# A change to a kernel

A Trainium2 kernel in raw Bass. Each change is traced through the code before it is run; then its result is given, and at the end why.

## The inputs

From the reference program:

~~~python
D_MODEL = 1024
BATCH = 1
SEQ = 1024
DEPTH = 2
D_MIX = D_MODEL
DN_HEADS = 4
DN_DK = 128
DN_DV = 128
DN_CONV = 4
DN_CHUNK = 64
DN_WIDTH = DN_HEADS * DN_DV
DN_KEY_WIDTH = DN_HEADS * DN_DK
GLA_HEADS = 4
GLA_DK = 64
GLA_DV = 128
GLA_GATE_RANK = 16
GLA_TAU = 16.0
GLA_CHUNK = 16
GLA_WIDTH = GLA_HEADS * GLA_DV
GLA_KEY_WIDTH = GLA_HEADS * GLA_DK
IN_SIZES = (DN_KEY_WIDTH, DN_KEY_WIDTH, DN_WIDTH,
            DN_WIDTH,
            DN_HEADS, DN_HEADS,
            GLA_KEY_WIDTH, GLA_KEY_WIDTH, GLA_WIDTH,
            GLA_WIDTH,
            GLA_GATE_RANK)
D_IN_PROJ = 3 * 512 + 512 + 4 + 4 + 256 + 256 + 512 + 512 + 16
DEEPNORM_ALPHA = (2.0 * DEPTH) ** 0.25
DEEPNORM_BETA = (8.0 * DEPTH) ** -0.25
NORM_EPS = 1e-6
GRID_W = 64
N_HEADS = 16
HEAD_DIM = D_MODEL // N_HEADS
NA_ROWS = 8
NA_COLS = 16
NA_QCOLS = NA_COLS
NA_KCOLS = 2 * NA_COLS
GQA_KV_HEADS = 4
GQA_GROUP = N_HEADS // GQA_KV_HEADS
Q_BLOCK = 128
ROPE_THETA = 10000.0
N_GROUPS = 4
TOP_K = 2
def setup_inputs(seed=0):
    out = dict(first_inputs(seed))
    for name, value in second_inputs(seed + 1).items():
        if name != "x":
            out[name + "_2"] = value
    return out
def setup_inputs(seed=0):
    import zlib
    import numpy as np
    out = dict(_drawn_inputs(seed))
    spreads = {}
    factors = {'gla_gate_b': 3.873,
     'dn_norm_g': 7.421,
     'gla_norm_g': 6.919,
     'ada_b_2': 4.082,
     'na_rpb_2': 8.0,
     'gqa_q_norm_2': 33.707,
     'gqa_k_norm_2': 28.215,
     'moe_b_group_2': 8.0,
     'moe_b_expert_2': 6.409}
    for name, (base, spread) in spreads.items():
        noise = np.random.default_rng([zlib.crc32(name.encode()), seed]).standard_normal(out[name].shape)
        drawn = base * np.exp(spread * noise) if base else spread * noise
        out[name] = __import__('jax').numpy.asarray(drawn.astype(out[name].dtype))
    for name, factor in factors.items():
        out[name] = (out[name] * factor).astype(out[name].dtype)
    return out
~~~

## The kernel

This version passes the check below. Parts that the changes do not touch are left out, as marked.

~~~python
import numpy as np
import concourse.bass as bass
from concourse import mybir
F32 = mybir.dt.float32
I32 = mybir.dt.int32
U32 = mybir.dt.uint32
ALU = mybir.AluOpType
ACT = mybir.ActivationFunctionType
AX = mybir.AxisListType
P = 128
SEQ = 1024
D = 1024
NT = SEQ // P
NK = D // P
HALF = 512
DEPTH = 2
ALPHA = (2.0 * DEPTH) ** 0.25
NEG = -1e30
DN_HEADS, GLA_HEADS, DN_DK, GLA_DK, GLA_DV, RANK = 4, 4, 128, 64, 128, 16
# ... lines 20 to 22 left out
C_GQ = C_A + DN_HEADS
C_GK = C_GQ + GLA_HEADS * GLA_DK
C_GV = C_GK + GLA_HEADS * GLA_DK
C_GZ = C_GV + GLA_HEADS * GLA_DV
# ... lines 27 to 55 left out
    return t
class Places:
    pass
# ... lines 59 to 65 stand in the diff
class Steps:
    def __init__(self, engine, semaphore):
        self.engine, self.semaphore, self.count = engine, semaphore, 0
# ... lines 69 to 72 left out
def make_memory(nc):
    def sb(name, shape, dt=F32):
        return nc.alloc_sbuf_tensor("sb_" + name, shape, dt)
    m = Places()
    m.sem = {name: nc.alloc_semaphore(name) for name in SEMAPHORES}
    numbers = [s.num for s in m.sem.values()]
# ... lines 79 to 84 left out
    m.ps = nc.alloc_psum_tensor("ps", [P, 8, HALF], F32)
# ... lines 86 to 88 left out
    m.mixT = sb("mixT", [P, NK, SEQ])
    m.work = sb("work", [P, 20 * SEQ])
    return m
def ident(m, n=P):
    return m.const[0:n, K_IDENT:K_IDENT + n]
def ones(m, rows=P):
    return m.const[0:rows, K_ONES:K_ONES + P]
def banks(m, b, rows=P):
    return m.ps[0:rows, b:b + 2, :].rearrange("p b n -> p (b n)")
def chunks(ap):
    return ap.rearrange("p (c n) -> p c n", n=P)
def spread(ap, n):
# ... lines 101 to 115 stand in the diff
def more_memory(nc, m):
    def sb(name, shape, dt=F32):
        return nc.alloc_sbuf_tensor("sb_" + name, shape, dt)
    m.rows = sb("rows", [36, SEQ])
# ... lines 120 to 126 left out
    m.cols, m.cols2 = sb("cols", [P, 64]), sb("cols2", [P, 64])
    m.stats, m.moments = sb("stats", [P, 2, 2, 6]), sb("moments", [P, NT, 2])
    m.mods = nc.dram_tensor("scratch_mods", [DEPTH, 6 * D], F32, kind="Internal").ap()
    m.gates, m.dest = sb("gates", [P, NT, TOP_K]), sb("dest", [P, TOP_K, NT], I32)
    m.overflow, m.slots = sb("overflow", [P, OVERFLOW + 1], I32), sb("slots", [P, N_BLOCKS], I32)
    m.index = sb("index", [P, 2], I32)
    m.h_dram = nc.dram_tensor("scratch_h", [SEQ, D], F32, kind="Internal").ap()
# ... lines 134 to 140 stand in the diff
        @block.vector
        def _(dve):
            dve.memset(m.one[:], 1.0)
            dve.memset(m.eps6[:], 1e-6)
            dve.memset(m.eps5[:], 1e-5)
    end_stage(nc, m)
DELTA, GATED = "delta", "gated"
JOBS = [DELTA] * DN_HEADS + [GATED] * (GLA_HEADS // 2)
DELTA_PIECES = (("k0", 6), ("k1", 7), ("q0", 6), ("q1", 7), ("v0", 6), ("v1", 7), ("z0", 6), ("z1", 6),
                ("sum_k0", 7), ("sum_k1", 7), ("sum_q0", 7), ("sum_q1", 7), ("kk0", 7), ("kk1", 7),
                ("v_tok0", 7), ("v_tok1", 7), ("k_tok0", 7), ("k_tok1", 7), ("qk0", 7), ("qk1", 7))
# ... lines 152 to 157 stand in the diff
        for name, bank in DELTA_PIECES if kind == DELTA else GATED_PIECES:
            place[job, name] = bank, used[bank]
            used[bank] += 1
    return place
def advance(work, n):
# ... lines 163 to 169 stand in the diff
    return [ap[:, half * HALF:(half + 1) * HALF] for half in range(2)]
def hybrid_buffers(m):
    b = Places()
    unit = [m.work[:, n * SEQ:(n + 1) * SEQ] for n in range(20)]
    unit += [m.x_tok[:, n, :] for n in range(NT)] + [m.mixT[:, 4 + n, :] for n in range(4)]
    b.w = [unit[n].rearrange("p (k n) -> p k n", k=NK) for n in (0, 1, 2, 3, 7, 9)]
    b.LT, b.k_beta, b.v_beta = unit[4:7]
    b.attnT, b.k_decay, b.qg, b.zT = unit[7:9], unit[9:11], unit[11:13], unit[13:15]
    b.X, b.XT, b.BT, b.T1 = unit[15], unit[16], unit[17:19], unit[19]
    b.wT, b.u, b.vn = b.BT[0], b.T1, b.X
# ... lines 180 to 185 stand in the diff
    b.gate_e, b.gate_pos = unit[20], unit[21]
    b.g_q, b.g_k, b.g_B = (unit[22], unit[13]), (unit[23], unit[18]), (unit[11], unit[19])
    b.g_z = (unit[24], unit[25]), (unit[14], unit[15])
    b.g_v = (unit[26], unit[27]), (unit[16], unit[17])
# ... lines 190 to 193 left out
    b.g_root = (unit[30], unit[20]), (unit[4], unit[5])
    b.c_dec, b.e_last = [m.cols[:, 8 * n:8 * n + 8] for n in range(2)], [m.cols[:, 16 + 8 * n:24 + 8 * n] for n in range(2)]
    b.c_bg = m.cols2[:, 0:32].rearrange("p (h c) -> p h c", h=4)
# ... lines 197 to 205 stand in the diff
POOL_SLOTS = {DELTA: {2: "difference", 3: "least", 5: "beta", 6: "upper"}, GATED: {}, None: {}}
def hybrid_stage(nc, m, l, a):
    s, b, place = m.sem, hybrid_buffers(m), piece_places()
# ... lines 209 to 211 left out
    columns_turned, out_loaded, columns_ready = s["signal_11"], s["signal_12"], s["signal_13"]
    w_loaded = [s[f"loaded_{x}"] for x in "abcde"] + [s["prefetched"]]
    G_loaded, beta_loaded = s["signal_14"], s["signal_15"]
    filled, freed = {6: s["signal_16"], 7: s["signal_17"]}, {6: s["signal_18"], 7: s["signal_19"]}
    convolved, silued, squared, rooted, normed = (s[f"signal_{n}"] for n in range(20, 25))
# ... lines 217 to 220 left out
    s_done, ws_ready, vn_ready, s_ready, o_ready, o_copied = (s[f"signal_{n}"] for n in range(42, 48))
    o_squared, n_summed, n_read, n_root, mixed = (s[f"signal_{n}"] for n in range(48, 53))
    gate_abs, gate_exp, gate_sum, least_e, exp_ready, q_ready, k_ready, a_ready, a_taken, attn_clear = (
# ... lines 224 to 229 stand in the diff
    norms_before = [min(job, DN_HEADS) + 2 * max(job - DN_HEADS, 0) for job in range(len(JOBS) + 1)]
    def kind_after(job):
        return JOBS[job + 1] if job + 1 < len(JOBS) else None
    def wait_filled(engine, job, name):
        bank, n = place[job, name]
        engine.wait_ge(filled[bank], n + 1)
        return m.ps[:, bank, :], freed[bank]
    def wait_freed(engine, job, name):
        bank, n = place[job, name]
        engine.wait_ge(freed[bank], n + 1)
# ... lines 240 to 243 left out
    with nc.Block() as block:
        @block.sync
        def _(sp):
# ... lines 247 to 253 left out
            def wait_piece(job, name):
                bank, n = place[job, name]
                sp.wait_ge(filled[bank], n + 1)
# ... lines 257 to 269 left out
            sp.wait_ge(dve_small, 3)
            sp.dma_start(g_dram[0:4, :], m.rows[32:36, :]).then_inc(rows_stored, 16)
# ... lines 272 to 277 stand in the diff
                    for i, name in enumerate(("k1", "q1", "v1", "z1")):
                        wait_piece(before, name)
# ... lines 280 to 282 left out
                else:
                    pair = job - DN_HEADS
                    columns = (C_GK + pair * P, C_GQ + pair * P, C_GZ + pair * 2 * P, C_GZ + pair * 2 * P + P,
                               C_GV + pair * 2 * P, C_GV + pair * 2 * P + P)
                    names = ("k1", "q1", "v1", "z1") if pair == 0 else ("k1", "q1", "zA1", "zB1", "vA1", "vB1")
                    for i, name in enumerate(names):
                        wait_piece(before, name)
                        load_weight(i, columns[i])
                    if pair == 0:
# ... lines 292 to 302 stand in the diff
            sp.wait_ge(x_back, 16 * NT)
            sp.wait_ge(out_loaded, 16 * (NK // 2))
        @block.tensor
        def _(pe):
            def take_bank(job, name):
                bank, n = place[job, name]
                if n:
                    pe.wait_ge(freed[bank], n)
                return bank
            def project(job, name, i, half):
                bank = take_bank(job, f"{name}{half}")
                if half == 0:
                    pe.wait_ge(w_loaded[i], 16 * (job + 1))
                for k in range(NK):
                    last = pe.matmul(m.ps[:, bank, :], b.w[i][:, k, :], m.xT[:, k, half * HALF:(half + 1) * HALF],
                                     start=(k == 0), stop=(k == NK - 1))
                    if k == NK - 1:
                        last.then_inc(filled[bank], 1)
                    yield
            def sum_squares(job, name, src, half, count):
                bank = take_bank(job, f"sum_{name}{half}")
                pe.wait_ge(squared, count)
                pe.matmul(m.ps[:, bank, :], ones(m), halves(src)[half], start=True, stop=True).then_inc(filled[bank], 1)
            def products(job, name, half, left, right, count):
                bank = take_bank(job, f"{name}{half}")
# ... lines 328 to 331 left out
                last.then_inc(filled[bank], 1)
            def turn(job, name, half, src, ready, count):
                bank = take_bank(job, f"{name}{half}")
# ... lines 335 to 338 left out
                last.then_inc(filled[bank], 1)
# ... lines 340 to 386 left out
            def gated_prologue(job):
                pair = job - DN_HEADS
                for half in range(2):
                    bank = take_bank(job, f"gate{half}")
                    pe.matmul(m.ps[:, bank, :], m.gate_w2[64:80, pair * P:(pair + 1) * P],
                              b.rT[:, half * HALF:(half + 1) * HALF], start=True, stop=True).then_inc(filled[bank], 1)
# ... lines 393 to 396 left out
                for i, name in ((4, "vA"), (5, "vB")):
                    for half in range(2):
                        bank = take_bank(job, f"{name}{half}")
                        if half == 0:
                            pe.wait_ge(w_loaded[i], 16 * (pair + 1))
                        for n in range(4 * NK):
                            t, k = half * 4 + n // NK, n % NK
                            last = pe.matmul(m.ps[:, bank, n // NK * P:(n // NK + 1) * P], m.xT[:, k, t * P:(t + 1) * P],
                                             b.w[i][:, k, :], start=(k == 0), stop=(k == NK - 1))
                            if n == 4 * NK - 1:
# ... lines 407 to 415 stand in the diff
                for n, src in enumerate([b.root] if JOBS[job] == DELTA else b.g_root[job - DN_HEADS]):
                    pe.wait_ge(o_squared, first + n + 1)
# ... lines 418 to 420 left out
            def delta_body(j, work):
# ... lines 422 to 471 left out
                for c in range(NT):
# ... lines 473 to 485 left out
                        last.then_inc(o_ready, 1)
                    advance(work, in_b)
# ... lines 488 to 494 stand in the diff
                for name in ("k0", "k1", "q0", "q1"):
                    wait_freed(pe, j, name)
                for i in range(n_levels + 1):
# ... lines 498 to 500 left out
                    for half in range(2):
# ... lines 502 to 508 left out
                        for c in range(4):
                            at = slice(half * HALF + c * P, half * HALF + (c + 1) * P)
                            for head in range(2):
                                rows = slice(64 * head, 64 * head + 64)
                                q_at, k_at = (q, k) if i == 0 else (b.qs[(i - 1) % 2], b.E[(i - 1) % 2])
# ... lines 514 to 529 stand in the diff
                for c in range(NT):
                    at = slice(c * P, (c + 1) * P)
                    if c < NT - 1:
                        if c >= 2:
                            pe.wait_ge(g_done, NT * g + c)
                        for head in range(2):
                            rows = slice(64 * head, 64 * head + 64)
# ... lines 537 to 540 left out
                    for head in range(2):
                        rows = slice(64 * head, 64 * head + 64)
                        pe.matmul(m.ps[:, 4 * head + c // 4, c % 4 * P:(c % 4 + 1) * P], b.S[rows, c % 2, :],
                                  b.g_qg[rows, at], start=True, stop=False)
                    for head in range(2):
                        last = pe.matmul(m.ps[:, 4 * head + c // 4, c % 4 * P:(c % 4 + 1) * P], v[head][:, at],
# ... lines 547 to 554 stand in the diff
                if n >= 6:
                    pe.wait_ge(copied_x[n % 2], (n - 6) // 2 + 1)
                for k in range(4):
# ... lines 558 to 570 left out
            pe.transpose(m.ps[:, 2, 0:52], b.params, ident(m, 52)).then_inc(params_turned, 1)
# ... lines 572 to 578 left out
            last.then_inc(columns_turned, 1)
# ... lines 580 to 585 left out
        def _(act):
            def silu_gate(j):
                for z in [b.zT[j % 2]] if JOBS[j] == DELTA else b.g_z[j - DN_HEADS]:
                    act.activation(z, z, ACT.Silu).then_inc(z_silued, 1)
            def evict(job, name, dst):
                src, free = wait_filled(act, job, name)
                act.copy(dst, src).then_inc(free, 1)
            def delta_prologue(j):
# ... lines 594 to 601 left out
                act.activation(b.decay, b.decay, ACT.Exp).then_inc(decayed, 1)
# ... lines 603 to 608 left out
                for n, x in enumerate((b.kT, b.qT)):
                    act.wait_ge(convolved, 3 * j + n + 1)
                    act.activation(x, x, ACT.Silu).then_inc(silued, 1)
                for n, (x, r) in enumerate(((b.kT, b.root_k), (b.qT, b.root_q))):
                    act.wait_ge(silued, 3 * j + n + 1)
# ... lines 614 to 617 left out
                for n, (name, r) in enumerate((("sum_k", b.root_k), ("sum_q", b.root_q))):
                    for half in range(2):
                        src, free = wait_filled(act, j, f"{name}{half}")
                        act.activation(halves(r)[half], src, ACT.Ln, bias=m.eps6[:]).then_inc(free, 1)
# ... lines 622 to 625 left out
                act.activation(b.vT, b.vT, ACT.Silu).then_inc(silued, 1)
# ... lines 627 to 631 left out
            def gated_prologue(j):
# ... lines 633 to 637 left out
                act.activation(b.gate_e, b.gate_e, ACT.Ln, bias=m.one[:]).then_inc(gate_exp, 1)
# ... lines 639 to 641 left out
                for half in range(2):
                    src, free = wait_filled(act, j, f"q{half}")
                    act.mul(halves(b.g_q[g])[half], src, GLA_DK ** -0.5).then_inc(free, 1)
                    yield f"q{half}"
                for x, dst in (("zA", b.g_z[g][0]), ("zB", b.g_z[g][1]), ("vA", b.g_v[g][0]), ("vB", b.g_v[g][1])):
# ... lines 647 to 655 stand in the diff
                for n, r in enumerate([b.root] if JOBS[job] == DELTA else b.g_root[job - DN_HEADS]):
                    act.wait_ge(n_summed, first + n + 1)
                    act.activation(r, banks(m, 2 + 2 * n), ACT.Ln, bias=m.eps6[:], scale=1.0 / P).then_inc(n_read, 1)
# ... lines 659 to 663 left out
            def delta_body(j, work):
                slot = ACT_SLOTS[kind_after(j)]
                act.wait_ge(first_turned, j + 1)
                act.copy(b.X, banks(m, 4)).then_inc(x_first, 1)
                for n in range(1, n_levels):
                    for half in range(2):
                        act.wait_ge(t_ready, 2 * (last_level * j + n - 1) + half + 1)
                        act.copy(halves(b.T1)[half], m.ps[:, half, :]).then_inc(t_copied, 1)
                    if n > 1:
                        act.wait_ge(x_turned, (last_level - 1) * j + n - 1)
                        act.copy(b.XT, banks(m, 4)).then_inc(xt_ready, 1)
# ... lines 675 to 681 left out
                act.copy(b.wT, banks(m, 0)).then_inc(w_copied, 1)
                until(work, slot.get("u"))
                for c in range(NT):
                    until(work, slot.get(f"a{c}"))
                    if c % 4 == 3:
                        act.wait_ge(o_ready, 2 * j + c // 4 + 1)
                        act.copy(halves(b.oT)[c // 4], m.ps[:, c // 4, :]).then_inc(o_copied, 1)
                act.wait_ge(o_copied, 2 * (j + 1))
                act.activation(b.root, b.oT, ACT.Square).then_inc(o_squared, 1)
# ... lines 691 to 801 left out
        def _(dve):
# ... lines 803 to 814 left out
            def delta_prologue(j):
# ... lines 816 to 832 left out
                for half in range(2):
                    src, free = wait_filled(dve, j, f"kk{half}")
# ... lines 835 to 1015 left out
    for dst, src in rows:
# ... lines 1017 to 1021 left out
def out_stage(nc, m, ln_g, ln_b, eps, gate=None, modulate=None, store=None, x_store=None, background=None):
    s = m.sem
    unit = [m.work[:, n * SEQ:(n + 1) * SEQ] for n in range(20)]
# ... lines 1025 to 1029 left out
    with nc.Block() as block:
        @block.sync
        def _(sp):
            if gate is not None:
                load_rows(sp, [(gate_row, gate)], gate_loaded)
            load_rows(sp, [(g_row, ln_g), (b_row, ln_b)], rows_loaded)
            if modulate is not None:
                load_rows(sp, [(scale_row, modulate[1]), (shift_row, modulate[0])], shift_loaded)
            if background is not None:
                background(sp)
            if store is not None:
                for t in range(NT):
                    sp.wait_ge(h_done, t + 1)
                    sp.dma_start(store[t * P:(t + 1) * P, :], h[t % 2]).then_inc(h_stored, 16)
                    sp.wait_ge(h_stored, 16 * (t + 1))
        @block.tensor
        def _(pe):
            def turn(t):
# ... lines 1048 to 1050 left out
                src = h[t % 2] if modulate is not None else m.x_tok[:, t, :]
# ... lines 1052 to 1069 left out
        def _(act):
# ... lines 1071 to 1076 left out
            for t in range(NT):
                root = m.cols[:, t:t + 1]
                act.wait_ge(var_ready, t + 1)
                act.activation(root, m.moments[:, t, 1:2], ACT.Ln, bias=eps[:]).then_inc(ln_ready, 1)
                act.wait_ge(ln_ready, t + 1)
                act.activation(root, root, ACT.Exp, scale=-0.5).then_inc(root_ready, 1)
# ... lines 1083 to 1091 left out
        def _(dve):
            dve.memset(unit[14], 0.0).then_inc(s["dve_done"], 1)
# ... lines 1094 to 1097 left out
            for t in range(NT):
# ... lines 1099 to 1118 left out
                dve.scalar_tensor_tensor(x, x, m.cols[:, t:t + 1], b_row, ALU.mult, ALU.add).then_inc(x_done, 1)
                if modulate is not None:
                    if t == 0:
                        dve.wait_ge(shift_loaded, 32)
                    if t >= 2:
                        dve.wait_ge(turned, 2 * (t - 1))
                        if store is not None:
                            dve.wait_ge(h_stored, 16 * (t - 1))
                    dve.wait_ge(x_done, t + 1)
                    dve.scalar_tensor_tensor(h[t % 2], scale_row, 1.0, x, ALU.add, ALU.mult).then_inc(scaled, 1)
                    dve.wait_ge(scaled, t + 1)
# ... lines 1130 to 1184 stand in the diff
def relative_bias(sp, m, a):
    s = m.sem
    rows = m.work[0:120, 14 * SEQ:14 * SEQ + 2 * P].rearrange("p (j n) -> p j n", j=2)
    table = a["na_rpb_2"][0].rearrange("h r c -> (h r) c").rearrange("(j p) c -> p j c", p=120)
    sp.wait_ge(s["dve_done"], 1)
    sp.dma_start(rows[:, :, 48:48 + 31], table).then_inc(s["loaded_c"], 16)
    sp.wait_ge(s["loaded_c"], 16)
    with sp.Fori(0, GRID) as i:
        dst = m.bias_dram[bass.ds((GRID - 1) - i, 1), :, :]
        sp.dma_start(dst.rearrange("a (j p) k -> p (a j) k", p=120),
                     rows[:, :, bass.ds(i, GRID)]).then_inc(s["stored"], 16)
    sp.wait_ge(s["stored"], 16 * GRID)
def clear_overflow(sp, m):
    s = m.sem
    sp.wait_ge(s["dve_done"], 1)
    y_blocks = m.y_dram.rearrange("(p b) d -> p b d", p=P)
    for b in range(N_EXPERTS, N_BLOCKS):
        sp.dma_start(y_blocks[:, b, :], m.work[:, 14 * SEQ:15 * SEQ]).then_inc(s["stored"], 16)
    sp.wait_ge(s["stored"], 16 * OVERFLOW)
NA_STEPS = NT * (D // P)
PIECES = 6
def neighbourhood_window(t):
    return min(max(2 * t - 4, 0), 8), 9 if 2 <= t <= 5 else 8
def neighbourhood_stage(nc, m, a):
    s = m.sem
# ... lines 1210 to 1216 left out
    at = [9 * SEQ]
# ... lines 1218 to 1233 left out
    with nc.Block() as block:
# ... lines 1235 to 1259 left out
        def _(pe):
            def project(pair):
                for j in range(PIECES):
                    piece, bank = PIECES * pair + j, 6 + j % 2
# ... lines 1264 to 1285 left out
            def scores(i):
                pair, t = divmod(i, NT)
                first, rows = neighbourhood_window(t)
# ... lines 1289 to 1323 left out
            def weigh(i):
                pair, t = divmod(i, NT)
                first, rows = neighbourhood_window(t)
# ... lines 1327 to 1354 left out
        def _(act):
            def evict(piece):
# ... lines 1357 to 1359 left out
                src = m.ps[:, 6 + j % 2, :]
# ... lines 1361 to 1450 left out
KV_HEADS, GROUP = 4, 4
# ... lines 1452 to 1468 left out
    at = [0]
# ... lines 1470 to 1487 left out
    root = m.cols2[:, 32:32 + half_tiles * n_norm]
# ... lines 1489 to 1493 left out
        def _(sp):
            def load_weights(g):
                for dst, col, n in ((slice(0, 4 * HD), g * 4 * HD, 4 * HD), (slice(4 * HD, 5 * HD), g * HD + D, HD),
                                    (slice(5 * HD, 6 * HD), g * HD + (D + KV_HEADS * HD), HD)):
                    load_columns(sp, w[:, :, dst], a["gqa_w_qkv_2"][0], col, n, loaded)
            load_weights(0)
            sp.dma_start(gain_q, a["gqa_q_norm_2"][0].partition_broadcast(P)).then_inc(tables, 16)
            sp.dma_start(gain_k, a["gqa_k_norm_2"][0].partition_broadcast(P)).then_inc(tables, 16)
            sp.dma_start(rope, a["rope"].rearrange("(t p) n -> p t n", p=P)).then_inc(tables, 16)
            for g in range(1, KV_HEADS):
                sp.wait_ge(projected, GQA_PIECES * (g - 1) + NT)
                load_weights(g)
            sp.wait_ge(projected, GQA_PIECES * (KV_HEADS - 1) + NT)
            load_out_weights(sp, m, a["gqa_w_o_2"][0], s["stored"])
            sp.wait_ge(s["stored"], 16 * (NK // 2))
# ... lines 1509 to 1724 left out
N_GROUPS, PER_GROUP, N_EXPERTS, D_EXPERT, TOP_K = 4, 8, 32, 512, 2
# ... lines 1726 to 1728 left out
def route_stage(nc, m, a, l):
    s = m.sem
    NL = N_GROUPS + N_EXPERTS
    base = 8 * SEQ
    at = [base]
# ... lines 1734 to 1740 left out
    w, bias, logits = take(NK, NL), take(NL), take(NT, NL)
# ... lines 1742 to 1747 left out
    counts, more, ends, starts = (take(N_EXPERTS) for _ in range(4))
# ... lines 1749 to 1754 left out
    summed, hot_ready, ranked, exp_in, exp_out, dest_ready, table_clear = (s[f"signal_{n}"] for n in range(7))
    with nc.Block() as block:
        @block.sync
        def _(sp):
            sp.dma_start(w[:, :, 0:N_GROUPS], a["moe_w_group_2"][l].rearrange("(k p) n -> p k n", p=P)).then_inc(
                s["loaded_a"], 16)
            sp.dma_start(w[:, :, N_GROUPS:NL], a["moe_w_expert_2"][l].rearrange("(k p) n -> p k n", p=P)).then_inc(
                s["loaded_a"], 16)
            sp.dma_start(bias[:, 0:N_GROUPS], a["moe_b_group_2"][l].partition_broadcast(P)).then_inc(s["loaded_b"], 16)
            sp.dma_start(bias[:, N_GROUPS:NL], a["moe_b_expert_2"][l].partition_broadcast(P)).then_inc(s["loaded_b"], 16)
            for dst, src in ((first_expert.gate[0], a["moe_w_gate_2"]), (first_expert.up[0], a["moe_w_up_2"])):
                sp.dma_start(dst, src[l, 0].rearrange("(k p) n -> p k n", p=P)).then_inc(s["loaded_d"], 16)
            sp.wait_ge(s["loaded_d"], 32)
            sp.wait_ge(s["loaded_b"], 32)
            sp.wait_ge(s["pool_step"], 1)
            sp.dma_start(m.slot_token.rearrange("(p b) o -> p (b o)", p=P), table_zero).then_inc(table_clear, 16)
            sp.wait_ge(table_clear, 16)
            sp.wait_ge(m.pool_dma[l]["scattered"], 16 * TOP_K * NT)
            sp.dma_start(m.slots[:], m.slot_token.rearrange("(p b) o -> p (b o)", p=P)).then_inc(s["loaded_c"], 16)
            sp.wait_ge(s["loaded_c"], 16)
        @block.tensor
        def _(pe):
            pe.wait_ge(s["loaded_a"], 32)
            for t in range(NT):
                for k in range(NK):
                    last = pe.matmul(m.ps[:, 0, t * NL:(t + 1) * NL], m.xT[:, k, t * P:(t + 1) * P], w[:, k, :],
                                     start=(k == 0), stop=(k == NK - 1))
            last.then_inc(summed, 1)
            pe.wait_ge(hot_ready, 1)
            for t in range(NT):
                out = m.ps[:, 1, t * N_EXPERTS:(t + 1) * N_EXPERTS]
                for b in range(t):
                    pe.matmul(out, ones(m), both[:, b, :], start=(b == 0), stop=False)
                pe.matmul(out, m.const[:, K_STRICT:K_STRICT + P], both[:, t, :], start=(t == 0), stop=True)
            for b in range(NT):
                last = pe.matmul(m.ps[:, 2, 0:N_EXPERTS], ones(m), both[:, b, :], start=(b == 0), stop=(b == NT - 1))
            last.then_inc(ranked, 1)
        @block.scalar
        def _(act):
            for n in range(2):
                act.wait_ge(exp_in, n + 1)
                dst = tmp8[:, :, 0:N_GROUPS] if n == 0 else e2[:, :, 0:1]
                act.activation(dst, dst, ACT.Exp).then_inc(exp_out, 1)
        @block.gpsimd
        def _(pool):
            pool.memset(table_zero, 0).then_inc(s["pool_step"], 1)
            pool.iota(tokens, pattern=[[P, NT]], base=0, channel_multiplier=1).then_inc(s["pool_step"], 1)
            pool.wait_ge(s["pool_step"], 2)
            pool.wait_ge(table_clear, 16)
            pool.wait_ge(dest_ready, 1)
            for t in range(NT):
                for c in range(TOP_K):
                    pool.indirect_dma_start(
                        m.slot_token, bass.IndirectOffsetOnAxis(m.dest[:, c, t:t + 1], 0),
                        tokens[:, t:t + 1], None).then_inc(m.pool_dma[l]["scattered"], 16)
# ... lines 1810 to 1885 left out
    mix, xT, work = (t.rearrange("p a n -> p (a n)") for t in (m.mixT[:], m.xT[:], m.work[:].unsqueeze(1)))
# ... lines 1887 to 1911 left out
    x_turned, x_copied, up_ready, silued, multiplied, h_turned, h_copied, y_ready, y_copied = (
        s[f"signal_{n}"] for n in range(9))
    stored = (s["stored"], s["prefetched"])
# ... lines 1915 to 1956 left out
    def _(act):
        def copy_x(n):
            act.wait_ge(x_turned, n + 1)
            act.copy(b.x_turned[n % 2][:, 0:HALF], m.ps[:, 0, :]).then_inc(x_copied, 1)
        copy_x(0)
        for n in range(n_blocks):
            act.wait_ge(up_ready, 2 * n + 1)
            act.activation(b.act[n % 2], m.ps[:, 2, :], ACT.Silu).then_inc(silued, 1)
            if n + 1 < n_blocks:
                copy_x(n + 1)
            act.wait_ge(h_turned, n + 1)
            act.copy(b.act_turned[n % 2], m.ps[:, 4, :]).then_inc(h_copied, 1)
            act.wait_ge(y_ready, 2 * n + 2)
            if n >= 2:
                act.wait_ge(stored[n % 2], 16 * (n // 2))
            act.copy(b.y[n % 2][:, HALF:D], m.ps[:, 6, :]).then_inc(y_copied, 1)
    @block.vector
    def _(dve):
        def copy_x(n):
            dve.wait_ge(x_turned, n + 1)
            dve.tensor_copy(b.x_turned[n % 2][:, HALF:D], m.ps[:, 1, :]).then_inc(x_copied, 1)
        copy_x(0)
        for n in range(n_blocks):
            dve.wait_ge(up_ready, 2 * n + 2)
            dve.wait_ge(silued, n + 1)
            dve.tensor_tensor(b.act[n % 2], b.act[n % 2], m.ps[:, 3, :], ALU.mult).then_inc(multiplied, 1)
            if n + 1 < n_blocks:
                copy_x(n + 1)
            dve.wait_ge(y_ready, 2 * n + 1)
            if n >= 2:
                dve.wait_ge(stored[n % 2], 16 * (n // 2))
            dve.tensor_copy(b.y[n % 2][:, 0:HALF], m.ps[:, 5, :]).then_inc(y_copied, 1)
# ... lines 1989 to 1995 left out
    loads, stored = (s["loaded_a"], s["loaded_b"]), (s["stored"], s["prefetched"])
    with nc.Block() as block:
        @block.sync
        def _(sp):
            sp.dma_start(b.down[0], a["moe_w_down_2"][l, 0].rearrange("(k p) n -> p k n", p=P)).then_inc(
                s["loaded_a"], 16)
            sp.wait_ge(s["loaded_a"], 16)
        @block.gpsimd
        def _(pool):
            gather_tokens(pool, m, b, 0, m.slots[:, 0:1], s["pool_step"], 1, gathered[0])
            pool.wait_ge(gathered[0], 16)
# ... lines 2007 to 2013 left out
            def _(sp):
                for n in range(AT_ONCE):
                    if n:
                        sp.wait_ge(y_ready, 2 * n)
                    load_expert(sp, m, a, l, b, (n + 1) % 2, expert(n + 1), loads[(n + 1) % 2])
                    if n:
                        sp.wait_ge(y_copied, 2 * n)
                        sp.dma_start(y_blocks[:, bass.ds(expert(n - 1), 1), :],
                                     b.y[(n - 1) % 2].unsqueeze(1)).then_inc(stored[(n - 1) % 2], 16)
                sp.wait_ge(y_copied, 2 * AT_ONCE)
                sp.dma_start(y_blocks[:, bass.ds(expert(AT_ONCE - 1), 1), :],
                             b.y[(AT_ONCE - 1) % 2].unsqueeze(1)).then_inc(stored[(AT_ONCE - 1) % 2], 16)
                for n in range(2):
                    sp.wait_ge(loads[n], 48 * (AT_ONCE // 2))
                    sp.wait_ge(stored[n], 16 * (AT_ONCE // 2))
            @block.gpsimd
            def _(pool):
                for n in range(AT_ONCE):
                    if n:
                        pool.wait_ge(x_turned, n)
                    gather_tokens(pool, m, b, (n + 1) % 2, m.slots[:, bass.ds(expert(n + 1), 1)], s["pool_step"],
                                  n + 1, gathered[(n + 1) % 2])
                    earlier = turn * (AT_ONCE // 2)
                    pool.wait_ge(gathered[(n + 1) % 2], (earlier + (n // 2 + 1 + n % 2)) * 16)
                    pool.sem_inc(tokens_ready, 1)
# ... lines 2039 to 2047 left out
                def _(sp):
                    expert = sp.value_load(m.overflow[0:1, bass.ds(o, 1)], min_val=0, max_val=N_EXPERTS - 1)
                    load_expert(sp, m, a, l, b, 0, expert, s["loaded_a"])
                    sp.wait_ge(y_copied, 2)
                    sp.dma_start(y_blocks[:, bass.ds(o + N_EXPERTS, 1), :], b.y[0].unsqueeze(1)).then_inc(s["stored"], 16)
                    sp.wait_ge(s["loaded_a"], 48)
                    sp.wait_ge(s["stored"], 16)
                @block.gpsimd
                def _(pool):
                    gather_tokens(pool, m, b, 0, m.slots[:, bass.ds(o + N_EXPERTS, 1)], s["pool_step"], 1,
                                  m.pool_dma[l]["gathered_more"])
                    pool.wait_ge(m.pool_dma[l]["gathered_more"], (o + 1) * 16)
                    pool.sem_inc(tokens_ready, 1)
                expert_engines(nc, m, block, b, 1, [(s["loaded_a"], 48)], [(tokens_ready, 1)])
            end_stage(nc, m)
def combine_stage(nc, m, l, ln_g, ln_b, gate, modulate=None, out=None):
    s = m.sem
    unit = [m.work[:, n * SEQ:(n + 1) * SEQ] for n in range(20)]
# ... lines 2066 to 2068 left out
     scaled_h, h_done, turned, copied, gate_ready, rows_ready, out_stored) = (s[f"signal_{n}"] for n in range(19))
    rows_loaded, gate_loaded, shift_loaded = s["loaded_a"], s["loaded_b"], s["loaded_c"]
    gathered = [m.pool_dma[l][name] for name in ("combined_a", "combined_b", "combined_c", "combined_d")]
    with nc.Block() as block:
        @block.sync
        def _(sp):
            load_rows(sp, [(gate_row, gate)], gate_loaded)
            load_rows(sp, [(g_row, ln_g), (b_row, ln_b)], rows_loaded)
            if modulate is not None:
                load_rows(sp, [(scale_row, modulate[1]), (shift_row, modulate[0])], shift_loaded)
            if out is not None:
                for t in range(NT):
                    sp.wait_ge(x_done, t + 1)
                    sp.dma_start(out[t * P:(t + 1) * P, :], m.x_tok[:, t, :]).then_inc(out_stored, 16)
                sp.wait_ge(out_stored, 16 * NT)
# ... lines 2084 to 2112 left out
        def _(pe):
            if modulate is None:
                return
            for t in range(NT):
                pe.wait_ge(h_done, t + 1)
                if t:
                    pe.wait_ge(copied, 2 * t)
                for half in range(2):
                    for k in range(4):
                        last = pe.transpose(m.ps[:, 6 + half, k * P:(k + 1) * P],
                                            h[t % 2][:, (4 * half + k) * P:(4 * half + k + 1) * P], ident(m))
                    last.then_inc(turned, 1)
        @block.scalar
        def _(act):
# ... lines 2127 to 2136 left out
            for t in range(NT):
                if t + 1 < NT:
                    weigh(t + 1)
                root = m.cols[:, t:t + 1]
                act.wait_ge(var_ready, t + 1)
                act.activation(root, m.moments[:, t, 1:2], ACT.Ln, bias=m.eps5[:]).then_inc(ln_ready, 1)
                act.wait_ge(ln_ready, t + 1)
                act.activation(root, root, ACT.Exp, scale=-0.5).then_inc(root_ready, 1)
# ... lines 2145 to 2149 left out
                act.activation(n_t[t % 2], m.x_tok[:, t, :], ACT.Identity, bias=m.cols[:, 8 + t:9 + t],
                               scale=root).then_inc(normed, 1)
# ... lines 2152 to 2156 left out
        def _(dve):
            st = Steps(dve, s["dve_step"])
            def modulated(t):
                dve.wait_ge(normed, t + 1)
                if t >= 2:
                    dve.wait_ge(turned, 2 * (t - 1))
# ... lines 2163 to 2175 left out
            for t in range(NT):
                x = m.x_tok[:, t, :]
                dve.wait_ge(weighted, t + 1)
                dve.scalar_tensor_tensor(y[t % 4][1], y[t % 4][1], m.gates[:, t, 1:2], y[t % 4][0],
                                         ALU.mult, ALU.add).then_inc(summed, 1)
# ... lines 2181 to 2194 left out
            if modulate is not None:
                modulated(NT - 1)
    end_stage(nc, m)
# ... lines 2198 to 2206 stand in the diff
        if l + 1 < DEPTH:
            out_stage(nc, m, a["ln_g"][l], a["ln_b"][l], m.eps6, x_store=m.x_dram,
# ... lines 2209 to 2242 left out
~~~

## The check

Each version is built for the chip and then run in the instruction-level simulator with its race detector on. The run must end, and the outputs must be finite and agree with the reference within bounds. A version can fail by a data race, a semaphore race, a deadlock, NaN or inf, wrong values, a read of memory that it has not written, or a refusal by the build. The simulator fills memory that was never written with NaN and refuses most reads of bytes that still belong to an earlier tile.

## Change 1, to the kernel above

~~~diff
--- before.py
+++ after.py
@@ -59,7 +59,7 @@
 SEMAPHORES = (
     ["loaded_a", "loaded_b", "loaded_c", "loaded_d", "loaded_e", "stored", "prefetched",
      "pe_done", "act_done", "dve_done", "pool_done", "act_step", "dve_step", "pool_step"]
-    + [f"signal_{n}" for n in range(76)])
+    + [f"signal_{n}" for n in range(80)])
 def end_stage(nc, m):
     nc.gpsimd.sem_clear(m.sem_range)
     nc.all_engine_barrier()
@@ -101,15 +101,20 @@
     return ap.unsqueeze(2).to_broadcast([ap.shape[0], ap.shape[1], n])
 def each_chunk(ap, c=NT):
     return ap.unsqueeze(1).to_broadcast([ap.shape[0], c, ap.shape[1]])
-def load_inputs_stage(nc, m, x, constants):
-    loaded_a, loaded_b = m.sem["loaded_a"], m.sem["loaded_b"]
+def load_inputs_stage(nc, m, x, constants, c):
+    loaded_a, loaded_b, loaded_c = m.sem["loaded_a"], m.sem["loaded_b"], m.sem["loaded_c"]
     with nc.Block() as block:
         @block.sync
         def _(sp):
             sp.dma_start(m.const[:], constants).then_inc(loaded_a, 16)
             sp.dma_start(m.x_tok[:], x[0].rearrange("(t p) d -> p t d", p=P)).then_inc(loaded_b, 16)
+            sp.dma_start(m.c_cols[:], c[0].rearrange("(k p) -> p k", p=P), allow_slow_non_contiguous=True).then_inc(loaded_c, 16)
             sp.wait_ge(loaded_a, 16)
             sp.wait_ge(loaded_b, 16)
+        @block.scalar
+        def _(act):
+            act.wait_ge(loaded_c, 16)
+            act.activation(m.c_cols[:], m.c_cols[:], ACT.Silu)
     end_stage(nc, m)
 def load_columns(engine, dst, w, column, n, semaphore):
     engine.dma_start(dst, w[:, bass.ds(column, n)].rearrange("(k p) n -> p k n", p=P)).then_inc(semaphore, 16)
@@ -134,7 +139,7 @@
     m.y_dram = nc.dram_tensor("scratch_y", [P * N_BLOCKS, D], F32, kind="Internal").ap()
     m.slot_token = nc.dram_tensor("scratch_slots", [P * N_BLOCKS, 1], I32, kind="Internal").ap()
     m.bias_dram = nc.dram_tensor("scratch_bias", [64, 240, 64], F32, kind="Internal").ap()
-    m.state = sb("state", [P, 2, P])
+    m.state, m.c_cols = sb("state", [P, 2, P]), sb("c_cols", [P, NK])
     m.v_tok, m.rope_gain = sb("v_tok", [P, 2, NT * HD]), sb("rope_gain", [P, 2 * HD + 512])
 def constants_stage(nc, m):
     with nc.Block() as block:
@@ -152,6 +157,8 @@
 GATED_PIECES = (("gate0", 6), ("gate1", 7), ("k0", 6), ("k1", 7), ("q0", 6), ("q1", 7), ("zA0", 6), ("zA1", 7),
                 ("zB0", 6), ("zB1", 7), ("vA0", 6), ("vA1", 7), ("vB0", 6), ("vB1", 7))
 N_DELTA_TILES = DN_HEADS
+N_MODS = 6
+MOD_SLOTS = {2: 0, 4: 1, 6: 2, "u": 3, "a5": 4}
 def piece_places():
     place, used = {}, {6: 0, 7: 0}
     for job, kind in enumerate(JOBS):
@@ -163,7 +170,7 @@
     for _ in range(n):
         next(work, None)
 def until(work, label):
-    for reached in work if label else ():
+    for reached in work if label is not None else ():
         if reached == label:
             return
 def halves(ap):
@@ -180,6 +187,7 @@
     b.raw, b.kT, b.qT, b.vT = unit[20:23], unit[23], unit[24], unit[25]
     b.root_k, b.root_q = b.raw[0], b.raw[1]
     b.G_row, b.decay, b.beta_row, b.oT, b.root = unit[26:31]
+    b.mod_w, b.mod_bias, b.mod_out = [unit[n] for n in (0, 1, 2, 3, 7, 9)], m.rows[0:N_MODS, :], halves(unit[11])
     b.small_w = m.work[:, 4 * SEQ:4 * SEQ + NK * 80].rearrange("p (k n) -> p k n", k=NK)
     b.abs_a, b.e_a, b.pos_a, b.g_rows = (unit[n][32:36, :] for n in (5, 6, 15, 19))
     b.params = unit[16][0:52, 0:P]
@@ -197,9 +205,9 @@
     b.S, b.rT = m.state, m.mixT[64:64 + RANK, NK - 1, :]
     return b
 GAPS = {DELTA: (4, 4, 1, 2), GATED: (5, 6, 2, 2), None: (0, 0, 0, 0)}
-ACT_SLOTS = {DELTA: {2: "k0", 3: "k1", 4: "decay", 5: "q1", 6: "squares", "u": "v1", "a0": "root", "a3": "z0", "end": "z1"},
+ACT_SLOTS = {None: MOD_SLOTS, DELTA: {2: "k0", 3: "k1", 4: "decay", 5: "q1", 6: "squares", "u": "v1", "a0": "root", "a3": "z0", "end": "z1"},
              GATED: {2: "k0", 3: "k1", 4: "q0", 5: "q1", 6: "zA1", "u": "zB0", "a0": "zB1", "a2": "vA0", "a4": "vA1",
-                     "a6": "vB0", "end": "vB1"}, None: {}}
+                     "a6": "vB0", "end": "vB1"}}
 DVE_SLOTS = {DELTA: {3: "k", 5: "q", "u": "v", "b1": "norm_k", "a2": "norm_q", "a3": "kk0", "a4": "kk1", "b4": "v_tok0",
                      "a5": "v_tok1", "a6": "k_tok0", "b6": "k_tok1", "a7": "qk0", "end": "qk1"},
              GATED: {0: "gate1", 1: "gate", 3: "B"}, None: {}}
@@ -224,6 +232,7 @@
         s[f"signal_{n}"] for n in range(53, 63))
     kd_diff, kd_exp, kd_ready, kd_turned, kd_copied, g_scaled, g_done, ds_ready = (s[f"signal_{n}"] for n in range(63, 71))
     x_back, z_silued, c_ready, upper_ready = (s[f"signal_{n}"] for n in range(71, 75))
+    mod_bias_loaded, mod_summed, mod_copied, mod_stored = (s[f"signal_{n}"] for n in range(76, 80))
     groups = [(t, g) for t in range(NT) for g in range(2)] if l == 0 else []
     n_levels = len(LEVELS)
     last_level = n_levels - 1
@@ -272,6 +281,8 @@
             sp.dma_start(g_dram[4:8, :], m.rows[0:4, :]).then_inc(rows_stored, 16)
             sp.wait_ge(rows_stored, 32)
             load_rows(0)
+            sp.wait_ge(columns_turned, 1)
+            sp.dma_start(b.mod_bias, a["ada_b_2"][l].rearrange("(v d) -> v d", d=D)).then_inc(mod_bias_loaded, 16)
             for job, kind in enumerate(JOBS[1:], 1):
                 before = job - 1
                 if kind == DELTA:
@@ -292,11 +303,23 @@
                         sp.wait_ge(o_ready, 2 * (job - 1))
                         load_weight(4, columns[4])
                         load_weight(5, columns[5])
+            def load_mod(n):
+                v, k = n // NK, n % NK
+                if n >= 6:
+                    sp.wait_ge(mod_summed, n - 5)
+                sp.dma_start(b.mod_w[n % 6], a["ada_w_2"][l, k * P:(k + 1) * P, v * D:(v + 1) * D]).then_inc(
+                    w_loaded[n % 6], 16)
             wait_piece(len(JOBS) - 1, "vB1")
+            for n in range(6):
+                load_mod(n)
             load_out_weights(sp, m, a["w_out"][l], out_loaded)
+            for n in range(6, 12):
+                load_mod(n)
             sp.wait_ge(mixed, norms_before[5])
             for t in range(2, NT):
                 sp.dma_start(m.x_tok[:, t, :], x_source[t * P:(t + 1) * P, :]).then_inc(x_back, 16)
+                for n in range(12 + 6 * (t - 2), 18 + 6 * (t - 2)):
+                    load_mod(n)
             sp.wait_ge(o_ready, 2 * len(JOBS))
             for t in range(2):
                 sp.dma_start(m.x_tok[:, t, :], x_source[t * P:(t + 1) * P, :]).then_inc(x_back, 16)
@@ -407,9 +430,29 @@
                                 last.then_inc(filled[bank], 1)
                             if n % 4 == 3:
                                 yield
+            def modulation():
+                pe.wait_ge(mod_bias_loaded, 16)
+                for n in range(N_MODS * NK):
+                    v, k = n // NK, n % NK
+                    bank = 6 + v % 2
+                    outs = [m.ps[64 * half:64 * half + 1, bank, :] for half in range(2)]
+                    if k == 0:
+                        if v < 2:
+                            wait_freed(pe, len(JOBS) - 1, f"vB{v}")
+                        else:
+                            pe.wait_ge(mod_copied, v - 1)
+                        for half in range(2):
+                            pe.matmul(outs[half], ident(m, N_MODS)[:, v:v + 1], halves(b.mod_bias)[half],
+                                      start=True, stop=False)
+                    pe.wait_ge(w_loaded[n % 6], 16 * ((len(JOBS) if n % 6 < 4 else GLA_HEADS // 2) + n // 6 + 1))
+                    for half in range(2):
+                        last = pe.matmul(outs[half], m.c_cols[:, k:k + 1], halves(b.mod_w[n % 6])[half],
+                                         start=False, stop=(k == NK - 1))
+                    last.then_inc(mod_summed, 1)
+                    yield
             def prologue(job):
                 if job >= len(JOBS):
-                    return iter(())
+                    return modulation()
                 return delta_prologue(job) if JOBS[job] == DELTA else gated_prologue(job)
             def norm_sums(job):
                 first = norms_before[job]
@@ -488,7 +531,7 @@
                 for _ in work:
                     pass
             def gated_body(j, work):
-                more = kind_after(j) is not None
+                steps = 4 if kind_after(j) is not None else 2
                 g = j - DN_HEADS
                 q, k, v = b.g_q[g], b.g_k[g], b.g_v[g]
                 norm_sums(j - 1)
@@ -514,16 +557,14 @@
                                 last = pe.matmul(m.ps[:, 2 * (n % 3) + head, c * P:(c + 1) * P], k_at[rows, at],
                                                  q_at[rows, at], start=True, stop=True)
                         last.then_inc(a_ready, 1)
-                        if more:
-                            advance(work, 4)
+                        advance(work, steps)
                 pe.wait_ge(kd_ready, g + 1)
                 pe.wait_ge(a_taken, 32 * g + 2 * 13 + 2)
                 for c in range(NT):
                     at = slice(c * P, (c + 1) * P)
                     last = pe.transpose(banks(m, 2)[:, at], b.k_dec[:, at], ident(m))
                 last.then_inc(kd_turned, 1)
-                if more:
-                    advance(work, 2)
+                advance(work, steps // 2)
                 pe.wait_ge(kd_copied, g + 1)
                 pe.wait_ge(g_scaled, g + 1)
                 pe.wait_ge(a_taken, 32 * (g + 1))
@@ -547,8 +588,7 @@
                                          b.attn[head][:, at], start=False, stop=True)
                     if c % 4 == 3:
                         last.then_inc(o_ready, 1)
-                    if more:
-                        advance(work, 4)
+                    advance(work, steps)
                 for _ in work:
                     pass
             for n, (t, g) in enumerate(groups):
@@ -647,9 +687,20 @@
                     for half in range(2):
                         evict(j, f"{x}{half}", halves(dst)[half])
                         yield f"{x}{half}"
+            def modulation():
+                for v in range(N_MODS):
+                    act.wait_ge(mod_summed, NK * (v + 1))
+                    if v >= 2:
+                        act.wait_ge(mod_stored, 16 * (v - 1))
+                    act.copy(b.mod_out[v % 2][0:65, :], m.ps[0:65, 6 + v % 2, :]).then_inc(mod_copied, 1)
+                    act.wait_ge(mod_copied, v + 1)
+                    act.dma_start(m.mods[l, v * D:(v + 1) * D].rearrange("(h n) -> h n", h=2),
+                                  b.mod_out[v % 2][0:65:64, :]).then_inc(mod_stored, 16)
+                    yield v
+                act.wait_ge(mod_stored, 16 * N_MODS)
             def prologue(job):
                 if job >= len(JOBS):
-                    return iter(())
+                    return modulation()
                 return delta_prologue(job) if JOBS[job] == DELTA else gated_prologue(job)
             def norm_roots(job):
                 first = norms_before[job]
@@ -1130,55 +1181,6 @@
                     dve.tensor_tensor(h[t % 2], h[t % 2], shift_row, ALU.add).then_inc(h_done, 1)
     end_stage(nc, m)
     m.xT, m.mixT = m.mixT, m.xT
-def modulation_stage(nc, m, a):
-    s = m.sem
-    groups = 6 * D // HALF
-    c_rows, c_cols = m.work[0:8, 0:P], m.cols[:, 0:8]
-    bias, row = m.work[0:1, SEQ:7 * SEQ], m.work[0:1, 7 * SEQ:13 * SEQ]
-    w = [m.mixT[:, 4 * n:4 * n + 4, :].rearrange("p a (b n) -> p (a b) n", n=HALF) for n in range(2)]
-    silued, turned, columns, summed, added = (s[f"signal_{n}"] for n in range(5))
-    with nc.Fori(0, DEPTH) as l:
-        with nc.Block() as block:
-            @block.sync
-            def _(sp):
-                sp.dma_start(c_rows, a["c_2"][0].rearrange("(k p) -> k p", p=P)).then_inc(s["loaded_c"], 16)
-                sp.dma_start(bias, a["ada_b_2"][bass.ds(l, 1), :]).then_inc(s["loaded_d"], 16)
-                for g in range(groups):
-                    if g >= 2:
-                        sp.wait_ge(summed, g - 1)
-                    src = a["ada_w_2"][bass.ds(l, 1), :, g * HALF:(g + 1) * HALF]
-                    sp.dma_start(w[g % 2], src.rearrange("a (k p) n -> p (a k) n", p=P)).then_inc(
-                        s["loaded_a" if g % 2 == 0 else "loaded_b"], 16)
-                sp.wait_ge(added, groups)
-                sp.dma_start(m.mods[bass.ds(l, 1), :], row).then_inc(s["stored"], 16)
-                sp.wait_ge(s["stored"], 16)
-            @block.scalar
-            def _(act):
-                act.wait_ge(s["loaded_c"], 16)
-                act.activation(c_rows, c_rows, ACT.Silu).then_inc(silued, 1)
-            @block.tensor
-            def _(pe):
-                pe.wait_ge(silued, 1)
-                pe.transpose(m.ps[:, 0, 0:8], c_rows, ident(m, 8)).then_inc(turned, 1)
-                pe.wait_ge(columns, 1)
-                for g in range(groups):
-                    pe.wait_ge(s["loaded_a" if g % 2 == 0 else "loaded_b"], 16 * (g // 2 + 1))
-                    if g >= 4:
-                        pe.wait_ge(added, g - 3)
-                    for k in range(NK):
-                        last = pe.matmul(m.ps[0:1, 1 + g % 4, :], c_cols[:, k:k + 1], w[g % 2][:, k, :],
-                                         start=(k == 0), stop=(k == NK - 1))
-                    last.then_inc(summed, 1)
-            @block.vector
-            def _(dve):
-                dve.wait_ge(turned, 1)
-                dve.tensor_copy(c_cols, m.ps[:, 0, 0:8]).then_inc(columns, 1)
-                dve.wait_ge(s["loaded_d"], 16)
-                for g in range(groups):
-                    at = slice(g * HALF, (g + 1) * HALF)
-                    dve.wait_ge(summed, g + 1)
-                    dve.tensor_tensor(row[:, at], m.ps[0:1, 1 + g % 4, :], bias[:, at], ALU.add).then_inc(added, 1)
-        end_stage(nc, m)
 HD = 64
 GRID = 64
 NA_RHO = 14
@@ -2198,9 +2200,8 @@
 def program(nc, a, out):
     m = make_memory(nc)
     more_memory(nc, m)
-    load_inputs_stage(nc, m, a["x"], a["constants"])
+    load_inputs_stage(nc, m, a["x"], a["constants"], a["c_2"])
     constants_stage(nc, m)
-    modulation_stage(nc, m, a)
     mods = [[m.mods[l, n * D:(n + 1) * D] for n in range(6)] for l in range(DEPTH)]
     for l in range(DEPTH):
         hybrid_stage(nc, m, l, a)
~~~

### Trace

1. The hunks in order.
   - `SEMAPHORES`: signals 76 to 79 are added.
   - `load_inputs_stage`: a DMA fills `m.c_cols` on `loaded_c`, then an in-place Silu.
   - `more_memory`: `c_cols` [128, 8].
   - `N_MODS`, `MOD_SLOTS`; `until` accepts label 0.
   - `hybrid_buffers`: `mod_w` = units 0,1,2,3,7,9, `mod_bias` = `m.rows[0:6]`, `mod_out` = the halves of unit 11.
   - `ACT_SLOTS[None]` is now `MOD_SLOTS`.
   - Four semaphore names are bound.
   - Sync: bias load after `columns_turned`, 48 `load_mod` calls.
   - Tensor: `modulation` in banks 6 and 7; `steps` replaces `more`.
   - Scalar: `modulation`, copying a bank and storing to `m.mods`.
   - `modulation_stage` and its call go.

2. `m.c_cols`. One DMA raises `loaded_c` to 16, and the scalar engine waits for 16 before its Silu. `c_cols[p,k]` = c[128k+p], which matches rows kP to (k+1)P of `ada_w_2`. The Silu runs once, so layer 1 does not repeat it. Its first tensor read comes stages later, behind `nc.all_engine_barrier()`. Settled.

3. Weight slots. Does `load_mod(0)` overwrite a projection weight still in use? `wait_piece(len(JOBS) - 1, "vB1")` means that the last projection matmul in order has completed, and those six units held weights only for projections. Slots 0 to 3 have had 6 loads and slots 4 and 5 have had 2. The tensor wait for n=0 is 16*(6+0+1)=112; for n=4 it is 16*(2+0+1)=48; for n=47 (slot 5) it is 16*(2+7+1)=160. Slot 5 gets 2+8=10 loads, so 160 agrees.

4. Slot reuse. `load_mod(6)` waits `mod_summed` >= 1, which is step 0 done; that step had waited for load 0. Load 47 waits 42, which is step 41. Each `w_loaded` semaphore therefore has one modulation load in flight, and the increments do not mix. The trips 12+6(t-2) to 18+6(t-2) for t=2..7 cover 12..47, 48 in all. The destination of `load_out_weights` is in left-out lines.

5. Bias. `m.rows[0:4]` is stored before `sp.wait_ge(rows_stored, 32)`, and the new `columns_turned` wait follows the turning. One DMA gives 16, and the tensor engine waits 16. `ident(m, 6)[:, v:v+1]` against six bias rows selects row v. Both operands start at partition 0 with K=6.

6. PSUM groups. For each v, outputs sit at partitions 0 and 64 of bank 6 + v%2. Both halves open with `start=True` and interleave. The Trainium skill (PSUM) says that the clearing covers the bank only in the quadrants written, so quadrants 0 and 2 do not disturb each other. v=0 and v=1 wait for vB0 and vB1 to be freed; v=2 waits `mod_copied` >= 1, v=5 waits 4. The scalar copy reads `m.ps[0:65, ...]`; rows 1 to 63 hold the older vB values, written and finite. Only rows 0 and 64 are stored.

7. Do the interleaved waits close a cycle? `a_taken` reaches 32 per pair, so 16 passes of two steps give 32 tensor steps. One after the turning makes 33, and eight chunks of two reach past 48. Scalar slot 2 needs 8 steps, met after level 1; slot 4 needs 16, after level 3; slot 6 needs 24, after level 5; "u" needs 32, after level 7; "a5" needs 40, after chunk 3. Tensor step 16 needs copy 1, from slot 2. Step 24 needs copy 2, step 32 copy 3, step 40 copy 4; each belongs to an earlier slot. Load 12 sits behind `mixed` >= 6, whose tensor part is the `norm_sums(j - 1)` at the body's head; the vector part is left out. No cycle is visible.

8. `mod_out`. Unit 11 is `g_B[0]` and `qg[0]`; pair 1 uses unit 19 as its B. Those users are of earlier jobs. Some gated buffers (lines 190 to 193) are left out, so an overlap with them cannot be settled.

9. `mod_stored`. The scalar sequence by hand:
   - v=0: copy to half 0, `mod_copied` 1, DMA S0 adds 16.
   - v=1: no `mod_stored` wait; copy to half 1, DMA S1 adds 16 on the same semaphore.
   - v=2: `act.wait_ge(mod_stored, 16)`, then a copy over half 0.
   
   Must S0 have landed at that wait? Nothing between S0's issue and S1's issue waits for S0, so both may be in flight. The time between the slots only makes this unlikely; it does not order it.

10. The Trainium skill (DMA: Bandwidth & Descriptors) says that each participating engine posts its own +1, that completion is not FIFO per issuing engine, and that two DMAs in flight on one semaphore can satisfy a wait early. It asks for one semaphore per in-flight slot. Here S0 and S1 both feed the count of 16: a mixture of S0's and S1's increments can meet it. The same holds at v=3 (wait 32, S1 and S2 open), v=4 (48) and v=5 (64). Only the closing `act.wait_ge(mod_stored, 96)` is a full total.

11. Does another wait order S0 before S1? `load_mod` waits `mod_summed`, tensor waits `mod_copied`, and neither depends on a store. So none does. Elsewhere stores in alternating buffers have a semaphore per parity, as `stored = (s["stored"], s["prefetched"])`, or are waited one by one, as `h_stored`; totals are used otherwise. The consequence of an early pass is the v=2 copy overwriting half 0 under S0's read.

12. The removed stage took its own waits and scratch with it. `m.mods` is now written in each hybrid stage, with the full wait of 96 before the scalar engine finishes. The reads by later stages of a given layer depend on the call order, mostly left out; the printed `program` lines begin each trip with `hybrid_stage`.

13. Ranking: the shared `mod_stored` with two stores open is present in the program on every schedule, and the first ambiguous wait is v=2 in layer 0. The overwrite of `mod_out` under a store is the same fault seen as data, and needs an unlucky timing. Counts, PSUM groups and weight slots close. The forecast is that the race detector objects to the wait on `mod_stored`.

Verdict before the run: it fails with a semaphore race (chance of passing: 35 in 100).

### Result

The version failed with a semaphore race.

~~~text
SemaphoreRace: Activation (I-3507) waits for semaphore $193 signal_79 >= 16, which can be met by Activation (I-3489) (incremented it to 16) and also by Activation (I-3497) (incremented it to 32): on hardware the wait may pass after either.
~~~

## Trying a fix

Steps 9 and 10 already found it: signal_79 is `mod_stored`, I-3507 is the wait for 16 at v=2, and I-3489 and I-3497 are the stores of v=0 and v=1. A repair can give each half of `mod_out` a separate count.

~~~diff
--- before.py
+++ after.py
@@ -60,5 +60,5 @@
     ["loaded_a", "loaded_b", "loaded_c", "loaded_d", "loaded_e", "stored", "prefetched",
      "pe_done", "act_done", "dve_done", "pool_done", "act_step", "dve_step", "pool_step"]
-    + [f"signal_{n}" for n in range(80)])
+    + [f"signal_{n}" for n in range(81)])
 def end_stage(nc, m):
     nc.gpsimd.sem_clear(m.sem_range)
@@ -233,5 +233,6 @@
     kd_diff, kd_exp, kd_ready, kd_turned, kd_copied, g_scaled, g_done, ds_ready = (s[f"signal_{n}"] for n in range(63, 71))
     x_back, z_silued, c_ready, upper_ready = (s[f"signal_{n}"] for n in range(71, 75))
-    mod_bias_loaded, mod_summed, mod_copied, mod_stored = (s[f"signal_{n}"] for n in range(76, 80))
+    mod_bias_loaded, mod_summed, mod_copied = (s[f"signal_{n}"] for n in range(76, 79))
+    mod_stored = s["signal_79"], s["signal_80"]
     groups = [(t, g) for t in range(NT) for g in range(2)] if l == 0 else []
     n_levels = len(LEVELS)
@@ -692,11 +693,12 @@
                     act.wait_ge(mod_summed, NK * (v + 1))
                     if v >= 2:
-                        act.wait_ge(mod_stored, 16 * (v - 1))
+                        act.wait_ge(mod_stored[v % 2], 16 * (v // 2))
                     act.copy(b.mod_out[v % 2][0:65, :], m.ps[0:65, 6 + v % 2, :]).then_inc(mod_copied, 1)
                     act.wait_ge(mod_copied, v + 1)
                     act.dma_start(m.mods[l, v * D:(v + 1) * D].rearrange("(h n) -> h n", h=2),
-                                  b.mod_out[v % 2][0:65:64, :]).then_inc(mod_stored, 16)
+                                  b.mod_out[v % 2][0:65:64, :]).then_inc(mod_stored[v % 2], 16)
                     yield v
-                act.wait_ge(mod_stored, 16 * N_MODS)
+                for n in range(2):
+                    act.wait_ge(mod_stored[n], 16 * (N_MODS // 2))
             def prologue(job):
                 if job >= len(JOBS):
~~~

Each half's store is issued only after the wait for that half's previous store, so the waits for 16 and 32 and the closing 48 each have one possible set of increments. One semaphore more must fit in `m.sem_range`, whose lines are left out. The larger risk is a second fault that the first hid: an overlap of unit 11 or of a weight slot with a gated buffer in left-out lines. Chance of passing: 77 in 100.

The patched version passed the check.

The pass confirms the split in the simulator: each half has its own count, and no left-out buffer overlap showed as a fault there. The patched version was not run on a chip. The patch cures the fault and adds no order beyond what reuse of a half needs: stores from the two halves may still be open together. It gives up nothing of the change and costs one semaphore, `signal_80`. The printed lines show no other place to mend.

## Why change 1 failed

The deciding rule is the check's, and the Trainium skill (DMA: Bandwidth & Descriptors) gives the reason for it: increments of two DMAs in flight can together meet a wait meant for one. Before the change, `modulation_stage` issued one store for each layer and followed it at once with `sp.wait_ge(s["stored"], 16)`, so no second store was open.

A chip could be harmed. The slowest dim of such a store is 2, so by the same page it uses 2 engines, and the sequencer posts the other 14 increments at once. Two stores could thus show 28 with no data moved, and the wait would not protect `b.mod_out[0]`. Whether the later copy actually overtakes the read was not run.

The trace in hindsight. The forecast was right, and by the true cause. Steps 9 and 10 decided it, and step 11 rightly found no other wait that orders S0 before S1. Its clause that neither `mod_summed` nor `mod_copied` depends on a store is too wide: from v=2 on, the copy that raises `mod_copied` follows a wait on `mod_stored`, and the tensor steps that wait for those copies follow it too. That order comes after S1 is issued, so it does not help the wait at v=2. The recounted numbers hold: 112, 48 and 160 in step 3, 42 in step 4, the 33 tensor steps of step 7 (which become 41 after chunk 3, and room for 49 after chunk 7), and the closing 96.

Step 3 omits that units 7 and 9 also serve `b.attnT` and `b.k_decay`. Steps 4, 7, 8 and 12 leaned on left-out lines: the destination of the out weights, the vector part of `mixed`, other users of unit 11, and the later reads of `m.mods`. The patched version keeps all of these unchanged, so its pass settles them for the check, not for a chip.

To carry over. When a wait on a DMA's semaphore guards the reuse of a buffer, list which DMAs on that semaphore may be open at the wait. If two of them may be open together there, a count on that semaphore shows that the older one has landed only if it includes the full increments of both. At v=3 that count is 48, while the wait asks for 32.
